# A change to a kernel

A Trainium2 kernel in Tile for eight cores. Each change is traced through the code before it is run; then its result is given, and at the end why.

## The inputs

From the reference program:

~~~python
D_MODEL = 1024
BATCH = 1
SEQ = 256
DEPTH = 2
CHUNK = 64
N_MIXERS = 2
CONV_WIDTH = 31
HGRN_EXPAND = 128
HGRN_HEADS = D_MODEL // HGRN_EXPAND
HEAD_K = HGRN_EXPAND
HEAD_V = D_MODEL // HGRN_HEADS
FFN_DIM = 2816
N_EXPERTS = 8
TOP_K = 2
EXPERT_DIM = 3584
N_EVEN = (DEPTH + 1) // 2
N_ODD = DEPTH // 2
EPS = 1e-6
kernel_name = "hybrid_conformer_hgrn2_moe_trunk"
_drawn_inputs = setup_float32
def setup_float32(seed: int = 0) -> dict:
    key = jax.random.key(0)
    ks = jax.random.split(key, 24)
    d, f32 = D_MODEL, jnp.float32
    def nrm(k, shape, fan_in, scale=1.0):
        return jax.random.normal(k, shape, f32) * (scale * fan_in ** -0.5)
    def gain(k, shape):
        return 1.0 + 0.05 * jax.random.normal(k, shape, f32)
    def bias(k, shape):
        return 0.02 * jax.random.normal(k, shape, f32)
    return {
        "x": jax.random.normal(ks[0], (BATCH, SEQ, d), f32),
        "norm_g": gain(ks[1], (DEPTH, 4, d)),
        "conv_w_in": nrm(ks[2], (N_EVEN, d, 2 * d), d),
        "conv_b_in": bias(ks[3], (N_EVEN, 2 * d)),
        "conv_dw_w": nrm(ks[4], (N_EVEN, CONV_WIDTH, d), CONV_WIDTH),
        "conv_dw_b": bias(ks[5], (N_EVEN, d)),
        "conv_ln_g": gain(ks[6], (N_EVEN, d)),
        "conv_ln_b": bias(ks[7], (N_EVEN, d)),
        "conv_w_out": nrm(ks[8], (N_EVEN, d, d), d),
        "conv_b_out": bias(ks[9], (N_EVEN, d)),
        "hgrn_w_in": nrm(ks[10], (N_ODD, d, 4 * d), d),
        "hgrn_lower_bounds": 0.5 * jax.random.normal(ks[11], (DEPTH, d), f32),
        "hgrn_norm_g": gain(ks[12], (N_ODD, HEAD_V)),
        "hgrn_w_out": nrm(ks[13], (N_ODD, d, d), d),
        "ffn_w_gu": nrm(ks[14], (N_EVEN, d, 2 * FFN_DIM), d),
        "ffn_w_down": nrm(ks[15], (N_EVEN, FFN_DIM, d), FFN_DIM),
        "moe_router": nrm(ks[16], (N_ODD, d, N_EXPERTS), d),
        "moe_w_gu": nrm(ks[17], (N_ODD, N_EXPERTS, d, 2 * EXPERT_DIM), d),
        "moe_w_down": nrm(ks[18], (N_ODD, N_EXPERTS, EXPERT_DIM, d), EXPERT_DIM),
    }
def setup_float32(seed=0):
    import zlib
    import numpy as np
    out = dict(_drawn_inputs(seed))
    spreads = {}
    factors = {}
    for name, (base, spread) in spreads.items():
        noise = np.random.default_rng([zlib.crc32(name.encode()), seed]).standard_normal(out[name].shape)
        drawn = base * np.exp(spread * noise) if base else spread * noise
        out[name] = __import__('jax').numpy.asarray(drawn.astype(out[name].dtype))
    for name, factor in factors.items():
        out[name] = (out[name] * factor).astype(out[name].dtype)
    return out
def setup_inputs():
    return {k: jnp.asarray(v).astype(jnp.bfloat16) for k, v in setup_float32(0).items()}
~~~

## The kernel

This version passes the check below. Parts that the changes do not touch are left out, as marked.

~~~python
import numpy as np
import concourse.bass as bass
from concourse import mybir
ALL = ("core_a", "core_b", "hbm")
BF = mybir.dt.bfloat16
FH = mybir.dt.float16
F32 = mybir.dt.float32
AF = mybir.ActivationFunctionType
OP = mybir.AluOpType
LNEXP = "natural_log_exp_and_others"
SILU = "silu_and_others"
GROUPS = [list(range(8))]
EPS = 1e-6
TAPS = [w for i in range(13) for w in ((i, 18 + i) if i < 13 else ())] + list(range(13, 18))
T = 256
TL = 32
C = 128
# ... lines 18 to 29 left out
def kernel(tc, ins, outs):
    nc = tc.nc
    V, S, G, PE, SP = nc.vector, nc.scalar, nc.gpsimd, nc.tensor, nc.sync
    def gate(dma, inst):
        a, b = _raw(dma), _raw(inst)
        tc.add_manual_dep(a, b.name, mybir.DependencyInfo(mybir.DependencyClass.Sync, mybir.DependencyReason.DATA), reason="pace the weight loads")
    def paced(inst, loads):
        for o, a in loads:
            gate(SP.dma_start(out=o, in_=a), inst)
    def bcast(dst, src, kind, pattern):
        with tc.collective(replica_groups=GROUPS, shared_outs=[dst], sems=1) as cc:
            (r,) = cc.sems
            inc = cc.remote_dma_broadcast_einops(dst, src, remote_sem=r, **{kind: pattern})
            cc.wait_inc(r, inc, acquire=[dst])
            return cc.last_trigger
    pid = SP.partition_id()
    with (
        tc.sbuf_pool(name="per", bufs=1) as per,
        tc.psum_pool(name="ps", bufs=7) as psp,
        tc.psum_pool(name="pj", bufs=1) as pjp,
        tc.manual_schedule(),
    ):
        def ps(shape, dt=F32):
            return psp.tile(shape, dt, name="ps", tag="ps")
        identb = per.tile([128, 128], BF, name="identb")
        identh = per.tile([128, 128], FH, name="identh")
        identf = per.tile([128, 128], F32, name="identf")
        onesm = per.tile([128, 128], BF, name="onesm")
        ones1 = per.tile([128, 128], BF, name="ones1")
        onesh = per.tile([128, 128], BF, name="onesh")
        epst = per.tile([128, 1], F32, name="epst")
        iota_c = per.tile([128, C], F32, name="iota_c")
        triu = per.tile([128, 128], BF, name="triu")
# ... lines 63 to 66 left out
        G.memset(identf[:], 0.0)
        G.affine_select(out=identf[:], in_=identf[:], pattern=[[-1, 128]], compare_op=OP.not_equal, fill=1.0, base=0, channel_multiplier=1)
        pj = pjp.tile([128, 128], F32, name="pj")
        def fill(n):
            for _ in range(n):
                PE.matmul(pj[:], onesm[:], onesm[:], start=True, stop=True)
        vec = per.tile([128, 128], F32, name="vec")
        hT = per.tile([128, 8, TL], F32, name="hT")
        eid = per.tile([128, 1], F32, name="eid")
        etab = nc.inline_tensor(np.arange(8, dtype=np.float32).reshape(8, 1), name="etab")
        def gcol(l, n):
            c = (l * 4 + n) * 8
            return vec[:, c:c + 8].unsqueeze(2).to_broadcast([128, 8, TL])
        def rstd(out, mean_sq, n):
            tmp = (per.tile([128, TL], F32, name="rtmp", tag="rtmp") if n <= TL else big_tmp)
            S.activation(out=tmp[:, 0:n], in_=mean_sq, func=AF.Ln, bias=epst[:])
            return S.activation(out=out, in_=tmp[:, 0:n], func=AF.Exp, scale=-0.5)
        def v3(c):
            return vecb[:, c:c + 8].unsqueeze(2).to_broadcast([128, 8, TL])
        def tok(t, k, j=None):
            a = t[:, k] if j is None else t[:, k, 4 * j:4 * j + 4]
            return a.rearrange("p r t -> p (r t)")
        def flat(ap):
            return ap.rearrange("p a b -> p (a b)")
        gsrc = ins["moe_w_gu"][0, 0].rearrange("(m p) f -> p m f", p=128)
        dsrc = ins["moe_w_down"][0, 0].rearrange("(m p) f -> p m f", p=128)
        def gu_halves(tiles, j):
            return [(t[:, :, h * 512:(h + 1) * 512], gsrc[:, :, h * 3584 + i * 512:h * 3584 + (i + 1) * 512])
                    for i, t in ((j, tiles[j]),) for h in range(2)]
        wgu = [per.tile([128, 8, 1024], BF, name=f"wgu{j}") for j in range(4)]
        first = [l for j in range(4) for l in gu_halves(wgu, j)]
        with tc.sbuf_pool(name="early", bufs=1) as ea:
            wfg = ea.tile([128, 8, 704], BF, name="wfg")
            wfd = ea.tile([128, 3, 1024], BF, name="wfd")
            whi = ea.tile([128, 8, 512], BF, name="whi")
            who = ea.tile([128, 1024], BF, name="who")
            sg = ea.tile([128, T], F32, name="sg")
            hid = ea.tile([128, 3, T], FH, name="hid")
            tf, Fp, Rp, kk, qq, so, rcp, og, ro, big_tmp = [ea.tile([128, T], F32, name=n) for n in ("tf", "Fp", "Rp", "kk", "qq", "so", "rcp", "og", "ro", "bt")]
            qd, kd, osq = [ea.tile([128, T], BF, name=n) for n in ("qd", "kd", "osq")]
            vv = ea.tile([128, 2, 128], FH, name="vv")
            at = ea.tile([128, 3, 128], FH, name="at")
            on = ea.tile([128, T], FH, name="on")
            qls = {L: ea.tile([128, T // (2 * L), L], FH, name=f"ql{L}") for L in (16, 32, 64, 128)}
            kls = {L: ea.tile([128, T // (2 * L), L], FH, name=f"kl{L}") for L in (16, 32, 64, 128)}
            wout = ea.tile([128, 8, 1024], BF, name="wout")
            xt = ea.tile([128, 2, 1024], BF, name="xt")
            rows = ea.tile([128, 128], BF, name="rows")
            xo = ea.tile([TL, 1024], BF, name="xo")
            win = ea.tile([128, 8, 256], BF, name="win")
            diag = ea.tile([128, 31, 128], BF, name="diag")
            rowb = ea.tile([32, 128], BF, name="rowb")
            brow = ea.tile([1, 1024], BF, name="brow")
            cmask = ea.tile([128, 128], F32, name="cmask")
            V.memset(rows[96:128, :], 0.0)
            V.memset(rowb[:], 0.0)
            for j in range(2):
                SP.dma_start(out=xt[:, j, :], in_=ins["x"][0, j * 128:(j + 1) * 128, :])
            S.dma_start(out=rows[0:64, :], in_=ins["norm_g"][:].rearrange("l n (m p) -> (l n m) p", p=128))
            S.dma_start(out=rows[64:95, :], in_=ins["conv_dw_w"][0])
            S.dma_start(out=rows[95:96, :], in_=ins["conv_dw_b"][:])
            SP.dma_start(out=rows[96:98, :], in_=ins["conv_b_in"][:].rearrange("o (h c) -> (o h) c", h=2)[:, bass.ds(pid * 128, 128)])
            S.preload_act_table_set(LNEXP)
            for h in (1, 0):
                SP.dma_start(out=win[:, :, h * 128:(h + 1) * 128],
                             in_=ins["conv_w_in"][0].rearrange("(m p) c -> p m c", p=128)[:, :, bass.ds(pid * 128 + h * 1024, 128)])
            SP.dma_start(out=rowb[0:8, :], in_=ins["conv_ln_g"][0].rearrange("(m p) -> m p", p=128))
            SP.dma_start(out=rowb[8:16, :], in_=ins["conv_ln_b"][0].rearrange("(m p) -> m p", p=128))
            SP.dma_start(out=rowb[16:18, :], in_=ins["hgrn_lower_bounds"][:])
            SP.dma_start(out=rowb[18:19, :], in_=ins["hgrn_norm_g"][:])
            SP.dma_start(out=xo[:], in_=ins["x"][0, bass.ds(pid * TL, TL), :])
            SP.dma_start(out=wout[:], in_=ins["conv_w_out"][0].rearrange("(m p) c -> p m c", p=128))
            SP.dma_start(out=brow[:], in_=ins["conv_b_out"][:])
            SP.dma_start(out=eid[:], in_=etab[bass.ds(pid, 1), :].to_broadcast([128, 1]))
            wr = per.tile([128, 8, 8], BF, name="wr")
            SP.dma_start(out=wr[:], in_=ins["moe_router"][0].rearrange("(m p) e -> p m e", p=128))
            for h in range(2):
                SP.dma_start(out=wfg[:, :, h * 352:(h + 1) * 352],
                             in_=ins["ffn_w_gu"][0].rearrange("(m p) c -> p m c", p=128)[:, :, bass.ds(pid * 352 + h * 2816, 352)])
            SP.dma_start(out=wfd[:, 0:2, :], in_=ins["ffn_w_down"][0, 0:256, :].rearrange("(m p) c -> p m c", p=128))
            SP.dma_start(out=wfd[0:96, 2, :], in_=ins["ffn_w_down"][0, 256:352, :])
            ms = ea.tile([128, 2], F32, name="ms")
# ... lines 149 to 177 stand in the diff
                e.tensor_scalar(out=diag[:, w, :], in0=identb[:], scalar1=vec[:, 64 + w:65 + w], scalar2=0.5, op0=OP.mult, op1=OP.mult)
            V.tensor_scalar(out=sm[:, 0:1], in0=vec[:, 97:98], scalar1=0.5, scalar2=None, op0=OP.mult)
            for w in range(12):
                tap(V, w)
            for w in range(18, 31):
                tap(G, w)
            pa, pg = ps([128, T]), ps([128, T])
# ... lines 185 to 196 stand in the diff
            pvb = ps([128, 32], BF)
            PE.transpose(pvb[:], rowb[:], identb[0:32, 0:32])
            V.tensor_copy(out=vecb[:], in_=pvb[:])
            V.tensor_copy(out=sm[:, 6:7], in_=vecb[:, 18:19])
            V.tensor_tensor(out=sm[:, 1:2], in0=vecb[:, 17:18], in1=vecb[:, 16:17], op=OP.subtract)
            S.activation(out=sm[:, 2:3], in_=sm[:, 1:2], func=AF.Tanh, scale=0.5)
            S.preload_act_table_set(LNEXP)
            V.tensor_scalar(out=sm[:, 3:4], in0=sm[:, 2:3], scalar1=0.25, scalar2=0.75, op0=OP.mult, op1=OP.add)
            V.tensor_scalar(out=sm[:, 4:5], in0=sm[:, 2:3], scalar1=-0.25, scalar2=0.25, op0=OP.mult, op1=OP.add)
            V.tensor_scalar(out=sm[:, 5:6], in0=sm[:, 4:5], scalar1=-1.0, scalar2=None, op0=OP.mult)
            pc = ps([128, T])
            for i, w in enumerate(TAPS):
                PE.matmul(pc[:], diag[:, w, :], upad[:, w:w + T], start=(i == 0), stop=(i == 30))
            yc = ea.tile([128, T], FH, name="yc")
            e0 = V.tensor_scalar(out=yc[:], in0=pc[:], scalar1=vec[:, 95:96], scalar2=None, op0=OP.add)
            paced(e0, [(whi[:, :, h * 128:(h + 1) * 128], ins["hgrn_w_in"][0].rearrange("(m p) c -> p m c", p=128)[:, :, bass.ds(pid * 128 + h * 1024, 128)]) for h in range(4)]
                  + [(who[:], ins["hgrn_w_out"][0])])
            ya = per.tile([128, 8, TL], FH, name="ya")
            bcast(ya[:], yc[:], "rearrange", "R p (S t) -> S p R t")
            G.iota(iota_c[:], pattern=[[1, C]], base=0, channel_multiplier=0, allow_small_or_imprecise_dtypes=True)
            G.memset(triu[:], 1.0)
            G.affine_select(out=triu[:], in_=triu[:], pattern=[[1, 128]], compare_op=OP.is_gt, fill=0.0, base=0, channel_multiplier=-1)
            G.memset(cmask[:], 1.0)
            G.affine_select(out=cmask[:], in_=cmask[:], pattern=[[1, 128]], compare_op=OP.is_ge, fill=0.0, base=0, channel_multiplier=-1)
            px = ps([128, 8, TL], BF)
# ... lines 222 to 227 stand in the diff
            y0 = ea.tile([128, 8, TL], F32, name="y0")
            V.tensor_tensor(out=y0[:], in0=ya[:], in1=pm[:].unsqueeze(1).to_broadcast([128, 8, TL]), op=OP.subtract)
            ysq = ea.tile([128, 8, TL], BF, name="ysq")
# ... lines 231 to 236 stand in the diff
            rv = ea.tile([128, TL], F32, name="rv")
            rstd(rv[:], pvv[:], TL)
            V.tensor_tensor(out=yg[:], in0=yg[:], in1=rv[:].unsqueeze(1).to_broadcast([128, 8, TL]), op=OP.mult)
            V.tensor_tensor(out=yg[:], in0=yg[:], in1=v3(8), op=OP.add)
            S.preload_act_table_set(SILU)
            z = ea.tile([128, 8, TL], FH, name="z")
# ... lines 243 to 321 stand in the diff
                for k in range(8):
# ... lines 323 to 338 stand in the diff
            def grow(L):
                f, r = seg(Fp, L), seg(Rp, L)
                ns = T // (2 * L)
                tot2 = f[:, :, 1, L - 1:L].to_broadcast([128, ns, L])
                if L == 1:
                    V.tensor_copy(out=r[:, :, 0, :], in_=tot2)
                    V.memset(r[:, :, 1, :], 1.0)
                else:
                    V.tensor_tensor(out=r[:, :, 0, :], in0=r[:, :, 0, :], in1=tot2, op=OP.mult)
                tot1 = f[:, :, 0, L - 1:L].to_broadcast([128, ns, L])
                V.tensor_tensor(out=f[:, :, 1, :], in0=f[:, :, 1, :], in1=tot1, op=OP.mult)
            for L in (1, 2, 4):
                grow(L)
            f8, r8, c8 = seg(Fp, 8), seg(Rp, 8), seg(rcp, 8)
            V.tensor_scalar(out=c8[:, :, 0, :], in0=r8[:, :, 0, :], scalar1=1e-37, scalar2=None, op0=OP.max)
            V.tensor_scalar(out=c8[:, :, 1, :], in0=f8[:, :, 1, :], scalar1=1e-37, scalar2=None, op0=OP.max)
            V.reciprocal(out=rcp[:], in_=rcp[:])
            V.tensor_tensor(out=seg(kd, 8)[:, :, 0, :], in0=seg(kk, 8)[:, :, 0, :], in1=r8[:, :, 0, :], op=OP.mult)
            V.tensor_tensor(out=seg(kd, 8)[:, :, 1, :], in0=seg(kk, 8)[:, :, 1, :], in1=c8[:, :, 1, :], op=OP.mult)
            V.tensor_tensor(out=seg(qd, 8)[:, :, 0, :], in0=seg(qq, 8)[:, :, 0, :], in1=c8[:, :, 0, :], op=OP.mult)
            V.tensor_tensor(out=seg(qd, 8)[:, :, 1, :], in0=seg(qq, 8)[:, :, 1, :], in1=f8[:, :, 1, :], op=OP.mult)
            pA = ps([128, 3, 128])
            for j in range(2):
                PE.matmul(pA[:, j, :], kd[:, j * 128:(j + 1) * 128], qd[:, j * 128:(j + 1) * 128], start=True, stop=True)
            grow(8)
            for L in (16, 32, 64, 128):
                ql = qls[L]
                kl = kls[L]
                V.tensor_tensor(out=kl[:], in0=seg(kk, L)[:, :, 0, :], in1=seg(Rp, L)[:, :, 0, :], op=OP.mult)
                V.tensor_tensor(out=ql[:], in0=seg(qq, L)[:, :, 1, :], in1=seg(Fp, L)[:, :, 1, :], op=OP.mult)
                for s in range(T // (2 * L)):
                    s0 = 2 * L * s
                    j, o = s0 // 128, s0 % 128
                    if L == 128:
                        dst = pA[:, 2, :]
                    else:
                        dst = pA[o:o + L, j, o + L:o + 2 * L]
                    PE.matmul(dst, kl[:, s, :], ql[:, s, :], start=True, stop=True)
                if L < 128:
                    grow(L)
            V.memset(at[:, 0:2, :], 0.0)
            for j in range(2):
                V.copy_predicated(out=at[:, j, :], mask=cmask[:].bitcast(mybir.dt.uint32), data=pA[:, j, :])
            S.copy(out=at[:, 2, :], in_=pA[:, 2, :])
            pO = ps([128, T])
            PE.matmul(pO[:, 0:128], vv[:, 0, :], at[:, 0, :], start=True, stop=True)
            PE.matmul(pO[:, 128:256], vv[:, 0, :], at[:, 2, :], start=True, stop=False)
            PE.matmul(pO[:, 128:256], vv[:, 1, :], at[:, 1, :], start=False, stop=True)
            S.activation(out=osq[:], in_=pO[:], func=AF.Square)
            V.scalar_tensor_tensor(out=og[:], in0=pO[:], scalar=sm[:, 6:7], in1=so[:], op0=OP.mult, op1=OP.mult)
            pR = ps([128, T])
# ... lines 390 to 404 stand in the diff
                    PE.matmul(pl[:, j, :], tok(u3, k, j), wr[:, k, :], start=(k == 0), stop=(k == 7))
            lg = per.tile([128, 2, 8], F32, name="lg")
            V.tensor_copy(out=lg[:], in_=pl[:])
            mx = per.tile([128, 2, 8], F32, name="mx")
            mi = per.tile([128, 2, 8], mybir.dt.uint32, name="mi")
            for j in range(2):
                V.max(out=mx[:, j, :], in_=lg[:, j, :])
                V.max_index(out=mi[:, j, :], in_max=mx[:, j, :], in_values=lg[:, j, :])
            df = per.tile([128, 2], F32, name="df")
# ... lines 414 to 420 stand in the diff
            V.tensor_scalar(out=pw[:, :, 1], in0=pw[:, :, 0], scalar1=-0.5, scalar2=0.5, op0=OP.mult, op1=OP.add)
# ... lines 422 to 429 stand in the diff
            PE.matmul(pp[:, 1:2], triu[:], mkb[:, 1:2], start=False, stop=True)
            pos = per.tile([128, 2], F32, name="pos")
            V.tensor_copy(out=pos[:], in_=pp[:])
            Pm = per.tile([128, 2, C], FH, name="Pm")
# ... lines 434 to 444 stand in the diff
                for m in range(8):
                    PE.transpose(tp[:, m, :], tok(u3, m, j), identh[:])
                if j:
# ... lines 448 to 454 stand in the diff
                    m = q * 4 + mm
                    for j in range(2):
                        PE.matmul(p[:, mm, :], ut[:, j, m * 128:(m + 1) * 128], Pm[:, j, :], start=(j == 0), stop=(j == 1))
                if q:
                    V.tensor_copy(out=xe[:, 4 * q:4 * q + 4, :], in_=p[:])
                else:
                    S.copy(out=xe[:, 4 * q:4 * q + 4, :], in_=p[:])
            pt = ps([128, T], FH)
            for j in range(2):
                PE.transpose(pt[:, j * 128:(j + 1) * 128], Pg[:, j, :], identh[:])
            gsel = per.tile([128, T], FH, name="gsel")
            V.tensor_copy(out=gsel[:], in_=pt[:])
            he = per.tile([128, 28, C], BF, name="he")
            pY = [ps([128, 512]) for _ in range(2)]
            def down(j):
                for h in range(2):
                    PE.matmul(pY[h][:], he[:, j, :], wd[j // 4][:, j % 4, h * 512:(h + 1) * 512], start=(j == 0), stop=(j == 27))
            for j2 in range(14):
                p = ps([128, 4, C])
                for h in range(2):
                    for i in range(2):
                        j = 2 * j2 + i
                        for k in range(8):
                            PE.matmul(p[:, h * 2 + i, :], wgu[j // 4][:, k, h * 512 + (j % 4) * 128:h * 512 + (j % 4) * 128 + 128], xe[:, k, :], start=(k == 0), stop=(k == 7))
                sg = per.tile([128, 2, C], F32, name="sge", tag="sge", bufs=2)
                S.activation(out=sg[:], in_=p[:, 0:2, :], func=AF.Silu)
                V.tensor_tensor(out=he[:, 2 * j2:2 * j2 + 2, :], in0=sg[:], in1=p[:, 2:4, :], op=OP.mult)
# ... lines 482 to 493 stand in the diff
                PE.transpose(pf2[:, b, :], hf2[:, b].rearrange("p t g -> p (t g)"), identf[:])
            fo = per.tile([128, 256], BF, name="fo")
            V.tensor_copy(out=fo[:], in_=pf2[:].rearrange("p b c -> p (b c)"))
            fin = per.tile([128, 8, 256], BF, name="fin", tag="rsd")
            bcast(fin[:], fo[:], "repeat", "R p f -> S p R f")
            SP.dma_start(out=outs[0][0].flatten().rearrange("(r p f) -> p r f", r=8, p=128), in_=fin[:])
~~~

## The check

Each version is built for the chip and then run in the instruction-level simulator with its race detector on. The run must end, and the outputs must be finite and agree with the reference within bounds. A version can fail by a data race, a semaphore race, a deadlock, NaN or inf, wrong values, a read of memory that it has not written, or a refusal by the build. The simulator fills memory that was never written with NaN and refuses most reads of bytes that still belong to an earlier tile. Tile gives a tile its slot at its first write; tiles of one tag take their slots in the order in which the code first writes them, while other ready work may be reordered; a deadlock over slots is found when the kernel is built. The race detector takes semaphore waits and drains, with what follows from them, as order. Queue order serves between TensorE's matmuls and transposes, except in the row-tile case below; on another engine it does not order a compute instruction's write after an earlier compute instruction's read, whatever the distance. It also counts as data races, when nothing orders them, two engines on one PSUM bank and 32-partition quadrant, reads included; two matmuls from different row tiles of one tiling mode into one bank and quadrant; and two Pool instructions in which different Q7 cores both read or both write the same 16 partitions, the cores being counted from each operand's start partition. A wait on an engine's compute instruction covers its earlier compute instructions. Most reads of SBUF or PSUM bytes last written under another tensor's name are refused, padding included.

## Change 1, to the kernel above

~~~diff
--- before.py
+++ after.py
@@ -149,29 +149,29 @@
             rs = ea.tile([128, 2], F32, name="rs")
             junk = ea.tile([128, 1024], BF, name="junk")
             junk2 = ea.tile([128, 1024], BF, name="junk2")
-            xn = ea.tile([128, 2, 1024], FH, name="xn")
-            fill(30)
-            S.activation(out=junk[:], in_=xt[:, 0, :], func=AF.Square, scale=1.0 / 32.0, accum_out=ms[:, 0:1])
+            fill(22)
+            tps = [ps([128, 4, T], BF) for _ in range(2)]
+            for j in range(2):
+                for m in range(8):
+                    PE.transpose(tps[m % 2][:, m // 2, j * 128:(j + 1) * 128], xt[:, j, m * 128:(m + 1) * 128], identb[:])
+            pv = ps([128, 128], BF)
+            PE.transpose(pv[:], rows[:], identb[:])
             V.tensor_copy(out=identb[:], in_=identf[:])
             V.tensor_copy(out=identh[:], in_=identf[:])
+            S.activation(out=junk[:], in_=xt[:, 0, :], func=AF.Square, scale=1.0 / 32.0, accum_out=ms[:, 0:1])
             V.scalar_tensor_tensor(out=junk2[:], in0=xt[:, 1, :], scalar=1.0 / 1024.0, in1=xt[:, 1, :], op0=OP.mult, op1=OP.mult, accum_out=ms[:, 1:2])
-            for j in range(2):
-                rstd(rs[:, j:j + 1], ms[:, j:j + 1], 1)
-                V.tensor_scalar(out=xn[:, j, :], in0=xt[:, j, :], scalar1=rs[:, j:j + 1], scalar2=None, op0=OP.mult)
-            S.preload_act_table_set(SILU)
-            pv = ps([128, 128], BF)
-            PE.transpose(pv[:], rows[:], identb[:])
             V.tensor_copy(out=vec[:], in_=pv[:])
             xnT = ea.tile([128, 8, T], FH, name="xnT")
-            tps = [ps([128, 4, T], FH) for _ in range(2)]
-            for j in range(2):
-                for m in range(8):
-                    PE.transpose(tps[m // 4][:, m % 4, j * 128:(j + 1) * 128], xn[:, j, m * 128:(m + 1) * 128], identh[:])
-            for m in range(8):
-                if m % 2:
-                    S.activation(out=xnT[:, m, :], in_=tps[m // 4][:, m % 4, :], func=AF.Copy, scale=vec[:, m:m + 1])
-                else:
-                    V.tensor_scalar(out=xnT[:, m, :], in0=tps[m // 4][:, m % 4, :], scalar1=vec[:, m:m + 1], scalar2=None, op0=OP.mult)
+            for m in range(0, 8, 2):
+                V.tensor_scalar(out=xnT[:, m, :], in0=tps[0][:, m // 2, :], scalar1=vec[:, m:m + 1], scalar2=None, op0=OP.mult)
+            for m in range(1, 8, 2):
+                S.activation(out=xnT[:, m, :], in_=tps[1][:, m // 2, :], func=AF.Copy, scale=vec[:, m:m + 1])
+            rstd(rs[:], ms[:], 2)
+            S.preload_act_table_set(SILU)
+            rl = ea.tile([128, 2, 128], F32, name="rl")
+            rall0 = ea.tile([128, T], F32, name="rall0")
+            for j in range(2):
+                V.tensor_copy(out=rl[:, j, :], in_=rs[:, j:j + 1].to_broadcast([128, 128]))
             sm = per.tile([128, 8], F32, name="sm")
             vecb = ea.tile([128, 32], F32, name="vecb")
             def tap(e, w):
@@ -185,12 +185,20 @@
             for h, p in ((1, pg), (0, pa)):
                 for k in range(8):
                     PE.matmul(p[:], win[:, k, h * 128:(h + 1) * 128], xnT[:, k, :], start=(k == 0), stop=(k == 7))
+                if h:
+                    prb = ps([128, T])
+                    for j in range(2):
+                        PE.matmul(prb[:, j * 128:(j + 1) * 128], rl[:, j, :], identf[:], start=True, stop=True)
+                    S.copy(out=rall0[:], in_=prb[:])
+            fill(12)
             th = ea.tile([128, T], F32, name="th")
             av = ea.tile([128, T], F32, name="av")
             upad = ea.tile([128, 30 + T], FH, name="upad")
             V.memset(upad[:, 0:30], 0.0)
-            S.activation(out=th[:], in_=pg[:], func=AF.Tanh, scale=0.5, bias=sm[:, 0:1])
-            V.tensor_scalar(out=av[:], in0=pa[:], scalar1=vec[:, 96:97], scalar2=None, op0=OP.add)
+            V.tensor_tensor(out=th[:], in0=pg[:], in1=rall0[:], op=OP.mult)
+            S.activation(out=th[:], in_=th[:], func=AF.Tanh, scale=0.5, bias=sm[:, 0:1])
+            V.tensor_tensor(out=av[:], in0=pa[:], in1=rall0[:], op=OP.mult)
+            S.activation(out=av[:], in_=av[:], func=AF.Identity, bias=vec[:, 96:97])
             V.scalar_tensor_tensor(out=upad[:, 30:], in0=th[:], scalar=1.0, in1=av[:], op0=OP.add, op1=OP.mult)
             for w in range(12, 18):
                 tap(V, w)
@@ -222,6 +230,7 @@
             for m in range(8):
                 PE.transpose(px[:, m, :], xo[:, m * 128:(m + 1) * 128], identb[0:TL, 0:TL])
             V.tensor_copy(out=hT[:], in_=px[:])
+            fill(14)
             pm = ps([128, TL])
             for m in range(8):
                 PE.matmul(pm[:], onesm[:], ya[:, m, :], start=(m == 0), stop=(m == 7))
@@ -231,6 +240,7 @@
             S.activation(out=ysq[:], in_=y0[:], func=AF.Square)
             yg = ea.tile([128, 8, TL], F32, name="yg")
             V.tensor_tensor(out=yg[:], in0=y0[:], in1=v3(0), op=OP.mult)
+            fill(14)
             pvv = ps([128, TL])
             for m in range(8):
                 PE.matmul(pvv[:], onesm[:], ysq[:, m, :], start=(m == 0), stop=(m == 7))
@@ -243,79 +253,100 @@
             S.activation(out=z[:], in_=yg[:], func=AF.Silu)
             S.preload_act_table_set(LNEXP)
             po = ps([128, 8, TL])
+            fill(30)
             for mo in range(8):
                 PE.matmul(po[:, mo, :], brow[:, mo * 128:(mo + 1) * 128], ones1[0:1, 0:TL], start=True, stop=False)
                 for k in range(8):
                     PE.matmul(po[:, mo, :], wout[:, k, mo * 128:(mo + 1) * 128], z[:, k, :], start=False, stop=(k == 7))
-            def msq(src, dst_rs):
+            def msq(src, dst_rs, warm=8):
                 sq = per.tile([128, 8, TL], BF, name="sq", tag="sq")
                 S.activation(out=sq[:], in_=src, func=AF.Square)
                 p = ps([128, TL])
+                fill(warm)
                 for m in range(8):
                     PE.matmul(p[:], onesm[:], sq[:, m, :], start=(m == 0), stop=(m == 7))
                 return rstd(dst_rs[:], p[:], TL)
             def b3(r):
                 return r[:].unsqueeze(1).to_broadcast([128, 8, TL])
-            def residual(u, l, n, out=None):
+            def residual(u, l, n, out):
                 r = per.tile([128, TL], F32, name="rr", tag="rr")
                 ug = per.tile([128, 8, TL], F32, name="ug", tag="ug")
                 msq(u, r)
                 V.tensor_tensor(out=ug[:], in0=u, in1=gcol(l, n), op=OP.mult)
                 V.tensor_tensor(out=ug[:], in0=ug[:], in1=b3(r), op=OP.mult)
-                if out is not None:
-                    gb = lambda a: a.rearrange("p (g b) t -> p g b t", b=2)
-                    return V.tensor_tensor(out=out, in0=gb(hT[:]), in1=gb(ug[:]), op=OP.add)
-                return V.tensor_tensor(out=hT[:], in0=hT[:], in1=ug[:], op=OP.add)
-            def norm_gather(l, n):
+                gb = lambda a: a.rearrange("p (g b) t -> p g b t", b=2)
+                return V.tensor_tensor(out=out, in0=gb(hT[:]), in1=gb(ug[:]), op=OP.add)
+            def residual_gather(u, l, n, l2, n2, loads):
                 r = per.tile([128, TL], F32, name="rr", tag="rr")
-                hg = per.tile([128, 8, TL], F32, name="ug", tag="ug")
+                ug = per.tile([128, 8, TL], F32, name="ug", tag="ug")
+                u2 = per.tile([128, 8, TL], F32, name="u2", tag="u2")
+                hg = per.tile([128, 8, TL], F32, name="hg", tag="hg")
                 hn = per.tile([128, 8, TL], FH, name="hn", tag="hn")
-                msq(hT[:], r)
-                V.tensor_tensor(out=hg[:], in0=hT[:], in1=gcol(l, n), op=OP.mult)
-                last = V.tensor_tensor(out=hn[:], in0=hg[:], in1=b3(r), op=OP.mult)
+                V.tensor_tensor(out=hg[:], in0=hT[:], in1=gcol(l2, n2), op=OP.mult)
+                msq(u, r)
+                V.tensor_tensor(out=ug[:], in0=u, in1=gcol(l, n), op=OP.mult)
+                V.tensor_tensor(out=u2[:], in0=ug[:], in1=gcol(l2, n2), op=OP.mult)
+                V.tensor_tensor(out=u2[:], in0=u2[:], in1=b3(r), op=OP.mult)
+                sent = V.tensor_tensor(out=hn[:], in0=hg[:], in1=u2[:], op=OP.add)
+                dst = per.tile([128, 8, 8, TL], FH, name="ag", tag="ag")
+                bcast(dst[:], hn[:], "repeat", "R p m t -> S p m R t")
+                V.tensor_tensor(out=ug[:], in0=ug[:], in1=b3(r), op=OP.mult)
+                V.tensor_tensor(out=hT[:], in0=hT[:], in1=ug[:], op=OP.add)
+                r2 = per.tile([128, TL], F32, name="r2", tag="r2")
+                msq(hT[:], r2, 20)
                 S.preload_act_table_set(SILU)
-                dst = per.tile([128, 8, 8, TL], FH, name="ag", tag="ag")
-                t = bcast(dst[:], hn[:], "repeat", "R p m t -> S p m R t")
-                return dst, last
-            def reduce_scatter(part):
-                dst = per.tile([128, 8, 8, TL], FH, name="rsd", tag="rsd")
-                t = bcast(dst[:], part[:], "rearrange", "R p m (S t) -> S p R m t")
+                rall = per.tile([128, 8, TL], F32, name="rall", tag="rall")
+                bcast(rall[:], r2[:], "repeat", "R p t -> S p R t")
+                paced(sent, loads)
+                return dst, rall[:].rearrange("p r t -> p (r t)")
+            def columns(rall):
+                p = ps([128, 2])
+                for j in range(2):
+                    PE.matmul(p[:, j:j + 1], rall[0:1, j * 128:(j + 1) * 128], identf[0:1, 0:1], start=True, stop=True)
+                c = per.tile([128, 2], F32, name="rcol", tag="rcol")
+                V.tensor_copy(out=c[:], in_=p[:])
+                return c
+            def reduce_scatter(nk, lhs, rhs, loads):
+                part = per.tile([128, 8, T], FH, name="part", tag="part")
+                dst = per.tile([128, 2, 8, 4, TL], FH, name="rsd", tag="rsd")
+                for h in range(2):
+                    for q in range(2 * h, 2 * h + 2):
+                        p = ps([128, 2, T])
+                        for mm in range(2):
+                            m = q * 2 + mm
+                            for k in range(nk):
+                                PE.matmul(p[:, mm, :], lhs(k, m), rhs(k), start=(k == 0), stop=(k == nk - 1))
+                        if q % 2:
+                            last = V.tensor_copy(out=part[:, 2 * q:2 * q + 2, :], in_=p[:])
+                        else:
+                            S.copy(out=part[:, 2 * q:2 * q + 2, :], in_=p[:])
+                    bcast(dst[:, h], part[:, 4 * h:4 * h + 4, :], "rearrange", "R p m (S t) -> S p R m t")
+                paced(last, loads)
+                fill(24)
                 p = ps([128, 8, TL])
-                for r in range(8):
-                    PE.matmul(flat(p[:]), identh[:], dst[:, r].rearrange("p m t -> p (m t)"), start=(r == 0), stop=(r == 7))
-                return p, t
-            def partial_out(nk, lhs, rhs):
-                part = per.tile([128, 8, T], FH, name="part", tag="part")
-                for q in range(4):
-                    p = ps([128, 2, T])
-                    for mm in range(2):
-                        m = q * 2 + mm
-                        for k in range(nk):
-                            PE.matmul(p[:, mm, :], lhs(k, m), rhs(k), start=(k == 0), stop=(k == nk - 1))
-                    if q % 2:
-                        last = V.tensor_copy(out=part[:, 2 * q:2 * q + 2, :], in_=p[:])
-                    else:
-                        S.copy(out=part[:, 2 * q:2 * q + 2, :], in_=p[:])
-                return part, last
-            residual(po[:], 0, 1)
-            u1, e1 = norm_gather(0, 2)
-            paced(e1, first[0:3])
+                for h in range(2):
+                    for r in range(8):
+                        PE.matmul(flat(p[:, 4 * h:4 * h + 4, :]), identh[:], dst[:, h, r].rearrange("p m t -> p (m t)"), start=(r == 0), stop=(r == 7))
+                return p
+            u1, rall = residual_gather(po[:], 0, 1, 0, 2, first[0:3])
+            fill(16)
             FT = (128, 128, 96)
+            up = [ea.tile([128, T], F32, name=f"up{i}") for i in range(2)]
             for j in range(3):
                 n = FT[j]
                 pg, pu = ps([128, T]), ps([128, T])
                 for p, off in ((pg, 0), (pu, 352)):
                     for k in range(8):
                         PE.matmul(p[0:n, :], wfg[:, k, off + j * 128:off + j * 128 + n], tok(u1, k), start=(k == 0), stop=(k == 7))
-                S.activation(out=sg[0:n, :], in_=pg[0:n, :], func=AF.Silu)
-                V.tensor_tensor(out=hid[0:n, j, :], in0=sg[0:n, :], in1=pu[0:n, :], op=OP.mult)
+                V.tensor_tensor(out=sg[0:n, :], in0=pg[0:n, :], in1=rall[0:n, :], op=OP.mult)
+                S.activation(out=sg[0:n, :], in_=sg[0:n, :], func=AF.Silu)
+                V.tensor_tensor(out=up[j % 2][0:n, :], in0=pu[0:n, :], in1=rall[0:n, :], op=OP.mult)
+                V.tensor_tensor(out=hid[0:n, j, :], in0=sg[0:n, :], in1=up[j % 2][0:n, :], op=OP.mult)
             S.preload_act_table_set(LNEXP)
-            part, e2 = partial_out(3, lambda k, m: wfd[0:FT[k], k, m * 128:(m + 1) * 128], lambda k: hid[0:FT[k], k, :])
-            u, t2 = reduce_scatter(part)
-            paced(e2, first[3:4])
-            residual(u[:], 0, 3)
-            u2, e3 = norm_gather(1, 0)
-            paced(e3, first[4:7])
+            fill(8)
+            u = reduce_scatter(3, lambda k, m: wfd[0:FT[k], k, m * 128:(m + 1) * 128], lambda k: hid[0:FT[k], k, :], first[3:4])
+            u2, rall = residual_gather(u[:], 0, 3, 1, 0, first[4:7])
+            fill(16)
             pf, pq, pog = ps([128, T]), ps([128, T]), ps([128, T])
             pvt = ps([128, 2, 128])
             def proj(p, h):
@@ -323,16 +354,21 @@
                     PE.matmul(p[:], whi[:, k, h * 128:(h + 1) * 128], tok(u2, k), start=(k == 0), stop=(k == 7))
             proj(pf, 1)
             proj(pq, 0)
+            rcol = columns(rall)
             for j in range(2):
                 for k in range(8):
                     PE.matmul(pvt[:, j, :], tok(u2, k, j), whi[:, k, 256:384], start=(k == 0), stop=(k == 7))
             proj(pog, 3)
-            S.activation(out=tf[:], in_=pf[:], func=AF.Tanh, scale=0.5)
+            V.tensor_tensor(out=tf[:], in0=pf[:], in1=rall, op=OP.mult)
+            S.activation(out=tf[:], in_=tf[:], func=AF.Tanh, scale=0.5)
+            V.tensor_tensor(out=qq[:], in0=pq[:], in1=rall, op=OP.mult)
             V.tensor_scalar(out=Fp[:], in0=tf[:], scalar1=sm[:, 4:5], scalar2=sm[:, 3:4], op0=OP.mult, op1=OP.add)
             V.tensor_scalar(out=kk[:], in0=tf[:], scalar1=sm[:, 5:6], scalar2=sm[:, 4:5], op0=OP.mult, op1=OP.add)
-            S.activation(out=qq[:], in_=pq[:], func=AF.Silu)
-            S.copy(out=vv[:], in_=pvt[:])
-            S.activation(out=so[:], in_=pog[:], func=AF.Silu)
+            S.activation(out=qq[:], in_=qq[:], func=AF.Silu)
+            for j in range(2):
+                S.activation(out=vv[:, j, :], in_=pvt[:, j, :], func=AF.Copy, scale=rcol[:, j:j + 1])
+            V.tensor_tensor(out=so[:], in0=pog[:], in1=rall, op=OP.mult)
+            S.activation(out=so[:], in_=so[:], func=AF.Silu)
             S.preload_act_table_set(LNEXP)
             def seg(t, L):
                 return t[:].rearrange("p (s h l) -> p s h l", h=2, l=L)
@@ -390,15 +426,12 @@
             PE.matmul(pR[:], onesh[:], osq[:], start=True, stop=True)
             rstd(ro[:], pR[:], T)
             V.tensor_tensor(out=on[:], in0=og[:], in1=ro[:], op=OP.mult)
-            part, e4 = partial_out(1, lambda k, m: who[:, m * 128:(m + 1) * 128], lambda k: on[:])
-            u, t4 = reduce_scatter(part)
-            paced(e4, first[7:8])
+            u = reduce_scatter(1, lambda k, m: who[:, m * 128:(m + 1) * 128], lambda k: on[:], first[7:8])
         with tc.sbuf_pool(name="late", bufs=1, reuse_waits="tile") as la:
             wd = [la.tile([128, 4, 1024], BF, name=f"wd{j}") for j in range(7)]
             wgu += [la.tile([128, 8, 1024], BF, name=f"wgu{j}") for j in (6, 5, 4)][::-1]
-            residual(u[:], 1, 1)
-            u3, e5 = norm_gather(1, 2)
-            paced(e5, [l for j in (4, 5, 6) for l in gu_halves(wgu, j)] + [(wd[j][:], dsrc[:, 4 * j:4 * j + 4, :]) for j in range(7)])
+            u3, rall = residual_gather(u[:], 1, 1, 1, 2, [l for j in (4, 5, 6) for l in gu_halves(wgu, j)] + [(wd[j][:], dsrc[:, 4 * j:4 * j + 4, :]) for j in range(7)])
+            fill(16)
             pl = ps([128, 2, 8])
             for j in range(2):
                 for k in range(8):
@@ -414,7 +447,9 @@
             pw = per.tile([128, 2, 2], F32, name="pw")
             eq = per.tile([128, 2, 2], F32, name="eq")
             mif = per.tile([128, 2, 2], F32, name="mif")
+            rcol = columns(rall)
             V.tensor_tensor(out=df[:], in0=mx[:, :, 0], in1=mx[:, :, 1], op=OP.subtract)
+            V.tensor_tensor(out=df[:], in0=df[:], in1=rcol[:], op=OP.mult)
             V.tensor_copy(out=mif[:], in_=mi[:, :, 0:2])
             V.tensor_scalar(out=eq[:], in0=mif[:], scalar1=eid[:], scalar2=None, op0=OP.is_equal)
             S.activation(out=pw[:, :, 0], in_=df[:], func=AF.Tanh, scale=0.5)
@@ -422,8 +457,10 @@
             V.tensor_scalar(out=pw[:, :, 0], in0=pw[:, :, 0], scalar1=0.5, scalar2=0.5, op0=OP.mult, op1=OP.add)
             mk = per.tile([128, 2], F32, name="mk")
             mkb = per.tile([128, 2], BF, name="mkb")
+            mkr = per.tile([128, 2], F32, name="mkr")
             V.tensor_tensor(out=mk[:], in0=eq[:, :, 0], in1=eq[:, :, 1], op=OP.add)
             V.tensor_copy(out=mkb[:], in_=mk[:])
+            V.tensor_tensor(out=mkr[:], in0=mk[:], in1=rcol[:], op=OP.mult)
             pp = ps([128, 2])
             PE.matmul(pp[:, 0:1], triu[:], mkb[:, 0:1], start=True, stop=True)
             PE.matmul(pp[:, 1:2], ones1[:], mkb[:, 0:1], start=True, stop=False)
@@ -434,11 +471,11 @@
             Pg = per.tile([128, 2, C], FH, name="Pg")
             gt = per.tile([128, 2], F32, name="gt")
             for j in range(2):
-                V.tensor_scalar(out=Pm[:, j, :], in0=iota_c[:], scalar1=pos[:, j:j + 1], scalar2=mk[:, j:j + 1], op0=OP.is_equal, op1=OP.mult)
+                V.tensor_scalar(out=Pm[:, j, :], in0=iota_c[:], scalar1=pos[:, j:j + 1], scalar2=mkr[:, j:j + 1], op0=OP.is_equal, op1=OP.mult)
             V.tensor_tensor(out=eq[:], in0=eq[:], in1=pw[:], op=OP.mult)
             V.tensor_tensor(out=gt[:], in0=eq[:, :, 0], in1=eq[:, :, 1], op=OP.add)
             for j in range(2):
-                V.tensor_scalar(out=Pg[:, j, :], in0=Pm[:, j, :], scalar1=gt[:, j:j + 1], scalar2=None, op0=OP.mult)
+                V.tensor_scalar(out=Pg[:, j, :], in0=iota_c[:], scalar1=pos[:, j:j + 1], scalar2=gt[:, j:j + 1], op0=OP.is_equal, op1=OP.mult)
             ut = per.tile([128, 2, 1024], FH, name="ut")
             for j in range(2):
                 tp = ps([128, 8, 128], FH)
@@ -448,7 +485,7 @@
                     V.tensor_copy(out=ut[:, j, :], in_=flat(tp[:]))
                 else:
                     S.copy(out=ut[:, j, :], in_=flat(tp[:]))
-            xe = per.tile([128, 8, C], FH, name="xe")
+            xe = per.tile([128, 8, C], FH, name="xe", tag="xe")
             for q in range(2):
                 p = ps([128, 4, C])
                 for mm in range(4):
@@ -482,12 +519,11 @@
             S.preload_act_table_set(LNEXP)
             for j in range(28):
                 down(j)
-            ye = per.tile([128, 1024], BF, name="ye")
+            ye = per.tile([128, 1024], BF, name="ye", tag="xe")
             S.copy(out=ye[:, 0:512], in_=pY[0][:])
             V.tensor_copy(out=ye[:, 512:], in_=pY[1][:])
-            part, _ = partial_out(1, lambda k, m: ye[:, m * 128:(m + 1) * 128], lambda k: gsel[:])
-            u, t6 = reduce_scatter(part)
-            hf2 = per.tile([128, 2, TL, 4], F32, name="hf2")
+            u = reduce_scatter(1, lambda k, m: ye[:, m * 128:(m + 1) * 128], lambda k: gsel[:], [])
+            hf2 = per.tile([128, 2, TL, 4], F32, name="hf2", tag="hg")
             residual(u[:], 1, 3, hf2[:].rearrange("p b t g -> p g b t"))
             pf2 = ps([128, 2, 128])
             for b in range(2):
~~~

### Trace

1. Hunks in the diff's order.
   - Hunk 1 drops `xn`. It moves the sixteen transposes and the `pv` transpose directly after `fill(22)`, with `xt` and `identb` as operands into BF `tps`. `rstd` moves later, and `rl` and `rall0` are added.
   - Hunk 2 adds `prb`, `S.copy` into `rall0`, `fill(12)`, and multiplies by `rall0` for `th` and `av`.
   - Hunks 3 and 4 add `fill(14)`.
   - Hunk 5 replaces `norm_gather` by `residual_gather` (tags `u2`, `hg`, `r2`, `rall`) and adds `columns`. It splits `reduce_scatter` in two broadcasts and scales the FFN products by `rall`.
   - Hunk 6 scales the HGRN projections by `rall` and `rcol`.
   - Hunk 7 moves to the new helpers for `u`, `u3` and the paced loads.
   - Hunks 8 to 11 use `rcol` in the router and in `Pm`, and give `xe` a tag.
   - Hunk 12 lets `ye` share tag `xe` and `hf2` share tag `hg`.

2. Hunk 1, the new order, read from the after side:
   `fill(22)`
   `tps = [ps([128, 4, T], BF) for _ in range(2)]`
   `PE.transpose(tps[m % 2][:, m // 2, ...], xt[:, j, ...], identb[:])`, sixteen times
   `PE.transpose(pv[:], rows[:], identb[:])`
   `V.tensor_copy(out=identb[:], in_=identf[:])`
   First trip: j=0, m=0 reads `xt[:, 0, 0:128]` and `identb`, and writes `tps[0][:, 0, 0:128]`. Middle trip: j=0, m=7 writes `tps[1][:, 3, 0:128]`. Last trip: j=1, m=7 writes `tps[1][:, 3, 128:256]`. All seventeen transposes read `identb`.

3. Who writes `identb` before the first of these reads? The tile is made by `identb = per.tile([128, 128], BF, name="identb")`. The pool has one buffer and no other tile is named so. The only printed write is the `V.tensor_copy` from `identf`, which stands after all seventeen transposes.
   In the earlier version that copy stood before `PE.transpose(pv[:], rows[:], identb[:])` and before any other printed use of `identb`. The old transposes of `xn` used `identh`, also written by then. So the move creates reads with no printed write ahead of them.

4. Could the left-out lines 63 to 66 write `identb`? Four constants are read without any printed write: `onesm` (in `fill`, and as the mean matrix), `ones1` (in the bias matmul), `onesh` (in the `pR` matmul) and `epst` (the bias in `rstd`). The gap holds four lines, between the tile declarations and `G.memset(identf[:], 0.0)`.
   Those four tiles account for four lines. `identf` itself is only begun after the gap, so an identity cast from it cannot stand there. The retained copy into `identb` would also be redundant if the gap had written it. Lines 18 to 29 stand outside the kernel function, before the tile exists. The gap's text is not printed, but everything printed points to no earlier write.

5. Could scheduling put the copy first? The kernel uses `tc.manual_schedule()`. Dependency tracking follows the access history in trace order: the transposes come first as readers, so the later copy is a write after a read. That makes the copy wait for the transposes, and no edge makes a transpose wait for the copy. A reorder in the useful direction would break that dependency.
   The tile also gets its slot at its first write, and at the first transpose that write has not been traced. The read therefore falls on a tile with no written contents.

6. Are the rest of the transposes' operands good? `xt` comes by two SP DMAs issued before them. `rows` is covered by V.memset of 96:128 and by DMAs. `xt` and `identb` are BF and so are `tps` and `pv`, which agrees with the Trainium skill's PSUM page: transposes write the input dtype uncast. Each `tps` tile is 4 × 256 × 2 = 2048 bytes, one bank. Only `identb` is missing.

7. Hunk 1, the rest. `xnT` even m reads `tps[0][:, m // 2]` on V, odd m reads `tps[1][:, m // 2]` on S. Separate tiles mean separate banks, so the two engines do not meet on a bank. `rs` is written as [128, 2] by `rstd(rs[:], ms[:], 2)`, after S wrote column 0 and V wrote column 1 of `ms`. `rl` broadcasts `rs` into both j before the matmul. These close, given valid inputs.

8. Hunk 2. With `rl[:, j, :]` stationary and `identf` moving, the product at [p, q] is rs[q], a row broadcast of the token scale, in 32-bit operands. The two column halves of `prb` are separate groups, each one matmul, so the second start clears bits but not data. `rall0` is then multiplied with `pg` and `pa`, one PSUM input each. The gains sit in `xnT`, so the scale commutes through the matmul. This closes.

9. Hunk 5, algebra. With `hT' = hT + ug*r`, `hn = hT*g2 + u*g1*g2*r` equals `hT'*g2`, so multiplying later by `rall` restores the norm. `hg` reads `hT` before `hT` is updated, in V's trace order. `rall` comes from `r2` of the updated `hT`. The token order `p r t` matches `tok`.
   In `reduce_scatter`, h=0 sends part rows 0:4 after q=0,1 and h=1 sends rows 4:8 after q=2,3. The final sum writes `p[:, 4h:4h+4]`, 128 columns, r from 0 to 7. Indices agree. For `up`, j=2 reuses `up[0]` from j=0, whose reader is tracked.

10. Hunks 6 to 11. `columns` multiplies a [1,128] row by `identf[0:1, 0:1]`, giving one scale per token in each column. The logits keep their order under a positive token scale, so `max_index` on raw logits is right, and `df` is scaled afterwards. `Pm` takes `mkr`. `Pg` has no mask, but `gt` is zero for unselected tokens. No fault here.

11. Hunk 12. `xe` and `ye` are both 2048 bytes. `ye` is first written after the `down` products, hence after the last read of `xe`. `hf2` is 2 × 32 × 4 × 4 = 1024 bytes, as is `hg`, whose last read is in the third `residual_gather`. These close. Space growth is small: `xn` frees 4 KiB and the additions are about as large.

12. Weighing. One fault stands: the transposes of `xt` and `rows` read `identb` ahead of its only write, on every core and every schedule, near the start of the kernel. It is met before any collective. It shows either as a refused read of a tile without contents or as NaN taken in by PE. The first description to apply is a read of memory never written. The only doubt is the unprinted four lines, which step 4 accounts for otherwise.

Verdict before the run: it reads memory that it has not written, or goes out of bounds (chance of passing: 4 in 100).

### Result

The version read memory that it had not written, or went out of bounds.

~~~text
concourse.bass_interp.WorkerFailure: Worker process crashed during simulation: 1 (exit code 1), 2 (exit code 1), 3 (exit code 1), 4 (exit code 1), 5 (exit code 1), 6 (exit code 1), 7 (exit code 1), 8 (exit code 1)
Worker 1 raised RuntimeError: Attempt to read data for sbuf tensor identb_107 (id: 6) accessed memory that's uninitialized
(The other workers' errors are in this exception's `raised`, and on stderr.)
~~~

## Trying a fix

Steps 2 to 5 found this fault: the message's `identb_107`, an uninitialized sbuf tensor, is the `identb` that the moved transposes read first. The repair has to write `identb` from `identf` ahead of them; `identh` is first read later and may stay.

~~~diff
--- before.py
+++ after.py
@@ -150,4 +150,5 @@
             junk = ea.tile([128, 1024], BF, name="junk")
             junk2 = ea.tile([128, 1024], BF, name="junk2")
+            V.tensor_copy(out=identb[:], in_=identf[:])
             fill(22)
             tps = [ps([128, 4, T], BF) for _ in range(2)]
@@ -157,5 +158,4 @@
             pv = ps([128, 128], BF)
             PE.transpose(pv[:], rows[:], identb[:])
-            V.tensor_copy(out=identb[:], in_=identf[:])
             V.tensor_copy(out=identh[:], in_=identf[:])
             S.activation(out=junk[:], in_=xt[:, 0, :], func=AF.Square, scale=1.0 / 32.0, accum_out=ms[:, 0:1])
~~~

With the copy first in program order, all seventeen transposes depend on it, and it depends on the Pool writes of `identf`, which need nothing from PE. No tile or slot is added. The remaining risk is a fault hidden so far: the new scale broadcasts, the split reduce-scatter, the shared tags `xe` and `hg`, or rounding. Steps 7 to 11 found those sound, so a pass is likely. Chance of passing: 85 in 100.

The patched version passed the check.

The run confirms that copying `identb` first removes the uninitialized read and that nothing else in the change fails the check; the patched version was not run on a chip. The patch cures the fault, adds only the order needed and gives up no part of the change. The forecast's "Steps 7 to 11 found those sound" is too wide: no step weighed rounding.

## Why change 1 failed

Tile draws dependencies from the order in which the code traces accesses. A read traced before any write of its tile has no writer to wait for, and a copy traced later becomes a write after that read. Before the change the copy into `identb` stood ahead of the `pv` transpose, and the sixteen transposes took `identh`, copied beforehand too.

The fault is not only the check's: the Trainium skill's tensor-engine page gives a transpose as `in.T @ identity`, so leftover bytes in `identb` would give wrong `xnT` and `vec` unless they happened to hold the identity already (not run on a chip).

The trace in hindsight. The verdict before the run was right. Steps 2, 3 and 5 decided it, and they hold. The run settles the doubt in step 4, which rested on left-out lines 63 to 66 and a guess that they fill `onesm`, `ones1`, `onesh` and `epst`: some of what the transposes read in `identb` had not been written by then.

Step 11's space remark, "the additions are about as large", was not added up; the patched version adds no tiles and passed, so space sufficed.

To carry over. When a change moves matmuls or transposes earlier or swaps their identity operand, find the printed write of every operand and check that it comes before the first read in the order the code traces them.
